# A change to a kernel

A Trainium2 kernel in raw Bass. Each change is traced through the code before it is run; then its result is given, and at the end why.

## The inputs

From the reference program:

~~~python
D_MODEL = 1024
BATCH = 1
SEQ = 2048
DEPTH = 1
CHUNK = 64
D_MIX = D_MODEL
ATTN_WIDTH = D_MIX // 2
HEAD_DIM = 64
N_HEADS = ATTN_WIDTH // HEAD_DIM
N_KV_HEADS = 2
GQA_GROUP = N_HEADS // N_KV_HEADS
WINDOW = 128
WINDOW_CHUNKS = WINDOW // CHUNK
ROPE_THETA = 500000.0
ROPE_DIM = HEAD_DIM // 4
POOL_WIDTH = D_MIX - ATTN_WIDTH
POOL_WINDOWS = (2, 4, 8, 16)
POOL_GROUP = POOL_WIDTH // len(POOL_WINDOWS)
KV_WIDTH = N_KV_HEADS * HEAD_DIM
IN_COLS = ATTN_WIDTH + 2 * KV_WIDTH + POOL_WIDTH
N_EXPERTS = 128
EXPERT_DIM = 256
TOP_K = 8
N_EXPERT_GROUPS = 8
TOPK_GROUPS = 4
ROUTED_SCALE = 2.5
SHARED_DIM = EXPERT_DIM
EXPERT_BLOCK = 128
EPS = 1e-6
N_MOD = 6
kernel_name = "hybrid_swa_sink_pool_moe_adaln_block"
_drawn_inputs = setup_inputs
def setup_inputs(seed: int = 0) -> dict:
    key = jax.random.key(seed)
    ks = jax.random.split(key, 24)
    nrm = lambda k, shape, s: jax.random.normal(k, shape, jnp.float32) * s
    L, D, E, F = DEPTH, D_MODEL, N_EXPERTS, EXPERT_DIM
    x = nrm(ks[0], (BATCH, SEQ, D), 1.0)
    c = nrm(ks[1], (BATCH, D), 1.0)
    offs = jax.random.randint(ks[2], (BATCH, 1), 0, 4096, dtype=jnp.int32)
    positions = (offs + jnp.arange(SEQ, dtype=jnp.int32)[None, :]).astype(jnp.int32)
    return {
        "x": x,
        "c": c,
        "positions": positions,
        "ada_w": nrm(ks[3], (L, D, N_MOD * D), 0.5 * D ** -0.5),
        "ada_b": nrm(ks[4], (L, N_MOD * D), 0.02),
        "norm1_g": 1.0 + nrm(ks[5], (L, D), 0.02),
        "w_in": nrm(ks[6], (L, D, IN_COLS), D ** -0.5),
        "attn_sinks": nrm(ks[7], (L, N_HEADS), 0.5),
        "pool_w": nrm(ks[8], (L, len(POOL_WINDOWS), POOL_GROUP, POOL_GROUP), POOL_GROUP ** -0.5),
        "pool_scale": 1.0 + nrm(ks[9], (L, POOL_WIDTH), 0.1),
        "w_out": nrm(ks[10], (L, D_MIX, D), D_MIX ** -0.5),
        "norm2_g": 1.0 + nrm(ks[11], (L, D), 0.02),
        "w_router": nrm(ks[12], (L, D, E), D ** -0.5),
        "router_bias": nrm(ks[13], (L, E), 0.01),
        "w_gate_e": nrm(ks[14], (L, E, D, F), D ** -0.5),
        "w_up_e": nrm(ks[15], (L, E, D, F), D ** -0.5),
        "w_down_e": nrm(ks[16], (L, E, F, D), F ** -0.5),
        "w_sh_gate": nrm(ks[17], (L, D, SHARED_DIM), D ** -0.5),
        "w_sh_up": nrm(ks[18], (L, D, SHARED_DIM), D ** -0.5),
        "w_sh_down": nrm(ks[19], (L, SHARED_DIM, D), SHARED_DIM ** -0.5),
        "final_g": 1.0 + nrm(ks[20], (D,), 0.02),
    }
def setup_inputs(seed=0):
    import zlib
    import numpy as np
    out = dict(_drawn_inputs(seed))
    spreads = {}
    factors = {'norm1_g': 3.485, 'attn_sinks': 200.0, 'final_g': 26.835}
    for name, (base, spread) in spreads.items():
        noise = np.random.default_rng([zlib.crc32(name.encode()), seed]).standard_normal(out[name].shape)
        drawn = base * np.exp(spread * noise) if base else spread * noise
        out[name] = __import__('jax').numpy.asarray(drawn.astype(out[name].dtype))
    for name, factor in factors.items():
        out[name] = (out[name] * factor).astype(out[name].dtype)
    return out
~~~

## The kernel

This version passes the check below. Parts that the changes do not touch are left out, as marked.

~~~python
import concourse.bass as bass
from concourse import mybir
from contextlib import ExitStack
import numpy as np
P = 128
T = 2048
D = 1024
KD = D // P
NT = T // P
HD = 64
NH = 8
QW = NH * HD
# ... lines 13 to 32 left out
DVE_PER_TILE = 40
# ... lines 34 to 44 left out
EDGE = 16
# ... lines 46 to 83 left out
    def link(self, ins):
        ins.then_inc(self.sem, 1)
        self.n += 1
        self.wait()
# ... lines 88 to 92 left out
def build(nc, A, out):
# ... lines 94 to 97 left out
    with ctx:
# ... lines 99 to 111 left out
        ident = C("ident")
# ... lines 113 to 118 left out
        A1, B1, A2, B2 = (arena[:, 20480 + n * D:20480 + (n + 1) * D] for n in range(4))
# ... lines 120 to 129 left out
        S = arena[:, 33792:44672]
# ... lines 131 to 138 left out
        xin = take(D)
        xn = xin
# ... lines 141 to 175 left out
        mod_b = arena[:, 38912:40448].rearrange("p (q n) -> p q n", q=3)
# ... lines 177 to 179 left out
        gain = arena[:, 41472:41984]
        smallc = sb("smallc", [P, 256])
        col = lambda n, w=1: smallc[:, n:n + w]
        ssq1, v1, l1, y1, t1, r1 = (col(n) for n in range(6))
# ... lines 184 to 197 left out
        recb = sb("recb", [P, 4], i32)
        tab = arena[0:1, 46208:46208 + NTABS * P].bitcast(i32)
        nu_i = sb("nu_i", [1, 1], i32)
        rec = sb("rec", [P, UNROLL, 2], i32)
# ... lines 202 to 217 stand in the diff
            w_g w_u w_d v_cg a_cd xg_r0 xg_r1 xg_r2 xg_r3 xg_used gu_done eg_done h_ready hT_p hT_a xgT_a xgT_v y_done y_v added
            f_add f_in0 f_in1 f_in2 f_in3 f_in4 f_sq f_v f_ln f_y f_out f_st f_g f_go f_ch""".split()
        s = {n: sem(n) for n in names}
        def W8(eng, name, val):
# ... lines 222 to 224 left out
        def settle(eng):
            eng.sem_inc(s["settled"], 1)
        def ok(j):
            return not isinstance(j, int) or 0 <= j < NT
        def tiles(eng, step, chain=None, per_tile=0, between={}):
            for i in range(-2, 2):
                step(i)
                if i in between:
                    between[i]()
            if chain:
                n0 = chain.n
            with eng.Fori(2, 14) as i:
                if chain:
                    chain.base, chain.n = eng.snap(i * per_tile + (n0 - 2 * per_tile)), 0
                step(i)
                if chain:
                    assert chain.n == per_tile, ("per tile", chain.n)
            if chain:
                chain.base, chain.n = 0, n0 + 12 * per_tile
            for i in range(14, 18):
                step(i)
                if i in between:
                    between[i]()
# ... lines 248 to 294 left out
        def _(sp):
            sp.dma_start(smallc[:, 0:KD], A["c"][0, :].rearrange("(k p) -> p k", p=P)).then_inc(s["c_vec"], 16)
            sp.dma_start(sinkb[:, :], A["attn_sinks"][0:1, :].to_broadcast([P, NH])).then_inc(s["c_pos"], 16)
            sp.dma_start(pos_i[:, :], A["positions"][0, :].rearrange("(t p) -> p t", p=P)).then_inc(s["c_pos"], 16)
            sp.dma_start(xin, A["x"][0][0:P, :]).then_inc(s["s_xin"], 16)
# ... lines 300 to 306 left out
            sp.dma_start(cst[:, b1:NCONST], A["consts"][:, b1:NCONST]).then_inc(s["c_cst"], 16)
            for m in range(NPC):
                piece(m)
            sp.dma_start(cst[:, 0:b0], A["consts"][:, 0:b0]).then_inc(s["c_cst"], 16)
            w_in = A["w_in"][0].rearrange("(c k p) n -> c p k n", p=P, k=2)
            for c in range(4):
                sp.dma_start(WRAW[:, 2 * c * IN:2 * (c + 1) * IN].rearrange("p (k n) -> p k n", k=2), w_in[c]).then_inc(s[f"c_win{c}"], 16)
            sp.wait_ge(s["v_fill"], 1)
# ... lines 315 to 321 stand in the diff
            sp.dma_start(pscale[:, :], A["pool_scale"][0, :].rearrange("(g d) -> d g", d=P)).then_inc(s["c_wt"], 16)
            sp.dma_start(rbias[:, :], A["router_bias"][0:1, :].to_broadcast([P, E])).then_inc(s["c_rest"], 16)
            sp.dma_start(cst[:, b0:b1], A["consts"][:, b0:b1]).then_inc(s["c_band"], 16)
            sp.wait_ge(s["c_win2"], 16)
            for m in range(KD, KD + NPC):
                piece(m)
            sp.wait_ge(s["z_rec"], 2)
            quarters = rec_tab[0:E * T, :].rearrange("(e h t) a -> h e (t a)", e=E, h=4)
            for n in range(4):
                sp.dma_start(quarters[n], pad_rec).then_inc(s["z_fill"], 16)
            sp.dma_start(rec_tab[E * T:E * T + P, :].rearrange("(p t) a -> p (t a)", p=1), pad_rec[0:1, 0:2 * P]).then_inc(s["z_fill"], 16)
            sp.wait_ge(s["p_xT"], 1)
            sp.dma_start(xin, A["x"][0][P:2 * P, :]).then_inc(s["s_xin"], 16)
# ... lines 335 to 337 left out
            sp.dma_start(wpf, wo[512:1024, :].rearrange("(j p) n -> p j n", p=P)).then_inc(s["c_wp"], 16)
            sp.wait_ge(s["p_xT"], 2)
            sp.dma_start(xin, A["x"][0][2 * P:3 * P, :]).then_inc(s["s_xin"], 16)
# ... lines 341 to 343 left out
            sp.dma_start(w_out[0:HD, 0:4, :], wo[0:256, :].rearrange("(j d) n -> d j n", d=HD)).then_inc(s["c_wo0"], 16)
            sp.dma_start(w_out[HD:P, 0:4, :], wo[256:512, :].rearrange("(j d) n -> d j n", d=HD)).then_inc(s["c_wo0"], 16)
            sp.wait_ge(s["p_pc"], NPIECE)
            sp.dma_start(w_rt, A["w_router"][0].rearrange("(p k) n -> p k n", p=P)).then_inc(s["c_rest"], 16)
            def step(i):
                if ok(i + 2) and not (isinstance(i, int) and i <= 0):
                    W8(sp, "p_xT", i + 2)
                    sp.dma_start(xin, rows(A["x"][0], i + 2)).then_inc(s["s_xin"], 16)
                if ok(i - 1):
                    W8(sp, "v_x1", i)
# ... lines 354 to 356 left out
                if ok(i - 1):
                    W8(sp, "v_h2", i)
# ... lines 359 to 361 left out
                if ok(i):
                    W8(sp, "st_h2", 16 * i)
                    W8(sp, "p_h2T", i)
                    if isinstance(i, int) and i == 0:
                        sp.wait_ge(s["v_fold"], 4)
# ... lines 367 to 394 left out
            def first_rows():
                sp.wait_ge(s["v_xn"], NT)
# ... lines 397 to 403 left out
            def modulation_row():
                sp.wait_ge(s["v_sum"], 3)
                for j in range(2):
                    sp.dma_start(g2_tab[:, 512 * j:512 * (j + 1)], mod_b[64 + 32 * j:65 + 32 * j, 2, :]).then_inc(s["g2_st"], 16)
            def gate2():
# ... lines 409 to 411 left out
                sp.wait_ge(s["g2_st"], 32)
                sp.wait_ge(s["p_wo"], NT)
                sp.dma_start(G2, g2_tab[0:1, :].to_broadcast([P, D])).then_inc(s["g2_ld"], 16)
            tiles(sp, step, between={0: modulation_row, NT - 2: shared_weights, NT - 1: gate2})
# ... lines 416 to 472 left out
            sp.dma_start(FG, A["final_g"].rearrange("(a n) -> a n", a=1).to_broadcast([P, D])).then_inc(s["f_g"], 16)
# ... lines 474 to 479 left out
            for n, (lo, hi) in enumerate(groups):
# ... lines 481 to 487 left out
        def _(g):
            v = pad_rec.rearrange("p (a b c) -> p a b c", b=P, c=2)
            g.iota(v[:, :, :, 0], pattern=[[0, T // P // 4], [1, P]], base=PAD, channel_multiplier=0).then_inc(s["z_rec"], 1)
            g.memset(v[:, :, :, 1], 0).then_inc(s["z_rec"], 1)
            g.wait_ge(s["z_dve"], 1)
            for n in range(2):
                g.dma_start(acc_tab[2 * T + n:2 * T + n + 1, 0:512], zeros).then_inc(s["added"], 16)
            def step(i):
                if ok(i - 2):
                    W8(g, "v_recs", i - 1)
# ... lines 498 to 501 left out
            g.wait_ge(s["z_fill"], 80)
            tiles(g, step)
# ... lines 504 to 509 left out
            g.memset(arena[:, 34816:34816 + AHEAD * D], 0.0).then_inc(s["z_pool"], 1)
# ... lines 511 to 516 left out
            g.wait_ge(s["z_pool"], 1)
# ... lines 518 to 546 left out
            g.sem_inc(s["f_go"], 1)
        @block.scalar
        def _(act):
            ch = Chain(act, s["a_ch"])
            A_ = nc.scalar.activation
            act.wait_ge(s["c_vec"], 16)
            A_(smallc[:, 8:16], smallc[:, 0:8], ACT.Exp, scale=-1.0).then_inc(s["a_c"], 1)
            act.wait_ge(s["v_trig"], 2)
            A_(trig[:, 0], trig[:, 0], ACT.Sin)
            A_(trig[:, 1], trig[:, 1], ACT.Sin).then_inc(s["a_trig"], 1)
            def w_in_high():
                for k in range(KD):
                    act.wait_ge(s[f"c_win{k // 2}"], 16)
                    nc.scalar.copy(WI[:, k * IN:(k + 1) * IN], WRAW[:, k * IN:(k + 1) * IN]).then_inc(s["a_wi"], 1)
            def step(i):
                if ok(i + 1):
                    W8(act, "p_xT", i + 2)
                    A_(xh[:, 0:4, :], B[2].rearrange("p (a b) -> p a b", a=4), ACT.Copy)
                    A_(xh[:, 4:8, :], B[3].rearrange("p (a b) -> p a b", a=4), ACT.Copy).then_inc(s["a_xT"], 1)
                if ok(i - 1):
                    W8(act, "v_x1", i)
                    ch.link(A_(sq, x1, ACT.Square, accum_out=ssq2))
                    act.sem_inc(s["a_sq2"], 1)
                    W8(act, "v_v2", i)
                    ch.link(A_(l2, v2, ACT.Ln))
                    A_(y2, l2, ACT.Exp, scale=-0.5).then_inc(s["a_y2"], 1)
                if ok(i):
                    W8(act, "v_sub", i + 1)
# ... lines 575 to 578 left out
                if ok(i + 2):
                    W8(act, "s_xin", 16 * i + 48)
                    ch.link(A_(sq, xin, ACT.Square, accum_out=ssq1))
                    act.sem_inc(s["a_sq1"], 1)
# ... lines 583 to 588 stand in the diff
                    A_(qk[:, 8:10, :], B[5][:, 0:P].rearrange("p (a b) -> p a b", a=2), ACT.Copy).then_inc(s["a_qk"], 1)
                if ok(i):
                    W8(act, "p_bd", i + 1)
                    A_(xh[:, 4:8, :], B[7].rearrange("p (a b) -> p a b", a=4), ACT.Copy).then_inc(s["a_mh"], 1)
                if ok(i + 1):
                    if ok(i):
                        ch.link(A_(uP, uC, ACT.Copy))
                    A_(uC[:, 0:256], B[5][:, 256:512], ACT.Copy)
                    A_(uC[:, 256:512], B[6][:, 0:256], ACT.Copy).then_inc(s["a_u"], 1)
                    if isinstance(i, int) and i == -1:
                        act.wait_ge(s["p_pw"], 1)
                        A_(poolwT, B[7].rearrange("p (a b) -> p a b", a=4), ACT.Copy).then_inc(s["a_pw"], 1)
                    if isinstance(i, int) and i == 0:
                        for j in range(8):
                            act.wait_ge(s["p_po"], j + 1)
                            A_(WHP[:, j // 2, (j % 2) * 512:(j % 2 + 1) * 512], pool_bank(j), ACT.Copy).then_inc(s["a_po"], 1)
                if ok(i - 1):
# ... lines 606 to 615 left out
                    A_(h2T[:, 0:4, :], B[2].rearrange("p (a b) -> p a b", a=4), ACT.Copy)
                    A_(h2T[:, 4:8, :], B[3].rearrange("p (a b) -> p a b", a=4), ACT.Copy).then_inc(s["a_h2T"], 1)
                if ok(i):
                    W8(act, "p_PT", i + 1)
                    A_(PT[:, 0:4, :], B[0].rearrange("p (a b) -> p a b", a=4), ACT.Copy).then_inc(s["a_PT"], 1)
                    if isinstance(i, int) and i == 0:
                        for k in range(2):
                            act.wait_ge(s["v_fold"], k + 1)
                            A_(WHA[:, k, :], waf[:, k, :], ACT.Copy).then_inc(s["a_wh"], 1)
                if ok(i - 1):
# ... lines 626 to 629 left out
                    W8(act, "v_mask", i - 1)
                    A_(scores, B[6][:, 0:E], ACT.Exp, scale=-1.0).then_inc(s["a_rt"], 1)
                if ok(i):
                    W8(act, "p_pv", i + 1)
                    A_(xh[:, 0:2, :], B[0][:, 0:256].rearrange("p (a b) -> p a b", a=2), ACT.Copy)
                    A_(mixf[:, 2:4, :], B[0][:, 256:512].rearrange("p (a b) -> p a b", a=2), ACT.Copy).then_inc(s["a_aT"], 1)
                if ok(i + 1):
                    if ok(i):
                        ch.link(A_(vE[HD:P, :], vC[HD:P, :], ACT.Copy))
                    A_(vE[0:HD, :], B[5][0:HD, P:2 * P], ACT.Copy)
                    A_(vC, B[5][:, P:2 * P], ACT.Copy).then_inc(s["a_v"], 1)
                if ok(i + 1):
                    W8(act, "p_qkT", i + 2)
                    A_(qT, B[6].rearrange("p (a b) -> p a b", a=4), ACT.Copy)
                    if ok(i):
                        ch.link(A_(kb[:, HD:P], kb[:, 3 * HD:4 * HD], ACT.Copy))
                    A_(kb[:, P:2 * P], B[7][:, 0:P], ACT.Copy)
                    A_(kb[:, 0:HD], B[7][:, 0:HD], ACT.Copy).then_inc(s["a_qkT"], 1)
# ... lines 648 to 651 left out
            def shared_hidden(j):
                act.wait_ge(s["sh_hp"], j + 1)
                W8(act, "sh_y", j - 1)
                A_(hTs[j % 2], hidden_bank(j).rearrange("p (a b) -> p a b", a=2), ACT.Copy).then_inc(s["sh_hT"], 1)
            w_in_high()
            act.wait_ge(s["v_wo"], 1)
            tiles(act, step, ch, ACT_PER_TILE)
# ... lines 659 to 666 left out
            def rows_upper():
                A_(xTm[:, 0:4, :], B[2].rearrange("p (a b) -> p a b", a=4), ACT.Copy).then_inc(s["xgT_a"], 1)
            def hidden_T():
                A_(hT, B[6][:, 0:F].rearrange("p (a b) -> p a b", a=2), ACT.Copy).then_inc(s["hT_a"], 1)
# ... lines 671 to 702 left out
            for n, (lo, hi) in enumerate(groups):
# ... lines 704 to 713 left out
        def _(v):
            ch = Chain(v, s["v_ch"])
            V = nc.vector
            link = ch.link
            V.memset(zeros, 0.0).then_inc(s["z_dve"], 1)
            V.memset(gain, 1.0)
            V.memset(mod_b, 0.0).then_inc(s["v_fill"], 1)
            v.wait_ge(s["c_vec"], 16)
# ... lines 722 to 725 left out
            V.tensor_copy(cb, smallc[:, 8:16].unsqueeze(2).to_broadcast([P, KD, P])).then_inc(s["v_cb"], 1)
            v.wait_ge(s["c_pos"], 32)
            v.wait_ge(s["c_cst"], 32)
            link(V.tensor_copy(col(192, NT), pos_i[:, :]))
            ang = trig[:, 1]
            link(V.tensor_tensor(trig[:, 1], col(192, NT).unsqueeze(2).to_broadcast([P, NT, ROT]),
                                 C("inv").unsqueeze(1).to_broadcast([P, NT, ROT]), ALU.mult))
# ... lines 733 to 743 left out
            V.tensor_scalar(turns, turns, LIM, -LIM, ALU.min, ALU.max).then_inc(s["v_trig"], 1)
            V.tensor_scalar(ang, ang, LIM, -LIM, ALU.min, ALU.max).then_inc(s["v_trig"], 1)
            V.tensor_scalar(tri16, C("iota"), C("tok")[:, 0:1], None, ALU.is_gt).then_inc(s["v_c16"], 1)
            V.memset(ones16, 1.0).then_inc(s["v_c16"], 1)
            V.tensor_copy(toki[:, :], C("tok"))
            v.wait_ge(s["a_trig"], 1)
            link(V.tensor_scalar(trig[:, 1, :, 0:8], trig[:, 1, :, 0:8], -1.0, None, ALU.mult))
            V.memset(vE, 0.0)
            V.memset(kb, 0.0)
            link(V.tensor_scalar(base, C("iota"), float(T), None, ALU.mult))
# ... lines 754 to 761 stand in the diff
                    add = V.scalar_tensor_tensor(out=mod_b[gained, q], in0=mod_b[gained, q], scalar=1.0, in1=gain[gained, :], op0=ALU.add, op1=ALU.mult)
                add.then_inc(s["v_sum"], 1)
# ... lines 764 to 780 stand in the diff
                v.wait_ge(s["z_fill"], 80)
                v.wait_ge(s["added"], 32)
            def rstd_begin(ssq, vv, ready, n):
                W8(v, ready[0], n)
                V.tensor_scalar(vv, ssq, 1.0 / D, EPS, ALU.mult, ALU.add).then_inc(s[ready[1]], 1)
            def rstd_end(vv, y, t, r, ready, got, n):
                W8(v, got, n)
                W8(v, ready, n)
                link(V.tensor_tensor(t, y, y, ALU.mult))
# ... lines 790 to 795 stand in the diff
                V.tensor_tensor(hbs.rearrange("t (k p) -> t p k", k=2), egs.rearrange("t (p k) -> t p k", k=2),
                                shared_bank(j)[:, F:2 * F].rearrange("t (p k) -> t p k", k=2), ALU.mult).then_inc(s["sh_h"], 1)
            def shared_out(j):
                v.wait_ge(s["sh_y"], j + 1)
                W8(v, "sh_st", 16 * (j - 1))
                if j == 0:
                    v.wait_ge(s["g2_ld"], 16)
                V.tensor_tensor(yss[j % 2][:, 0:512], B[4], G2[:, 0:512], ALU.mult)
                V.tensor_tensor(yss[j % 2][:, 512:1024], B[5], G2[:, 512:1024], ALU.mult).then_inc(s["sh_ys"], 1)
            def shared(j):
                shared_gated(j)
                shared_out(j - 1)
            def next_rows(i):
                if ok(i + 2):
                    rstd_end(v1, y1, t1, r1, "v_v1", "a_y1", i + 3)
                    W8(v, "p_xT", i + 2)
                    link(V.scalar_tensor_tensor(out=xn, in0=xin, scalar=r1, in1=A1, op0=ALU.mult, op1=ALU.mult))
                    V.tensor_tensor(xn, xn, B1, ALU.add).then_inc(s["v_xn"], 1)
            def attention_low(i):
                W8(v, "a_aT", i + 1)
                V.tensor_tensor(xl[:, 0:2, :], B[0][:, 0:256].rearrange("p (a b) -> p a b", a=2), xhf[:, 0:2, :], ALU.subtract).then_inc(s["v_al"], 1)
            def step(i):
                last_tile = isinstance(i, int) and i == NT
                if ok(i - 1):
# ... lines 820 to 822 left out
                    V.tensor_tensor(x1[:, 512:1024], B[5], xres[:, 512:1024], ALU.add).then_inc(s["v_x1"], 1)
                if ok(i + 1):
                    W8(v, "a_xT", i + 2)
                    V.tensor_tensor(xl[:, 0:4, :], B[2].rearrange("p (a b) -> p a b", a=4), xhf[:, 0:4, :], ALU.subtract)
                    V.tensor_tensor(xl[:, 4:8, :], B[3].rearrange("p (a b) -> p a b", a=4), xhf[:, 4:8, :], ALU.subtract).then_inc(s["v_xl"], 1)
                if ok(i):
# ... lines 829 to 836 left out
                    V.tensor_scalar(sneg, smax, -1.0, None, ALU.mult).then_inc(s["v_sub"], 1)
                    if isinstance(i, int) and i == 0:
                        v.wait_ge(s["c_wt"], 16)
                        v.wait_ge(s["c_wp"], 16)
                        for g_ in range(NPG):
                            V.scalar_tensor_tensor(out=wpf[:, g_, :], in0=wpf[:, g_, :], scalar=pscale[:, g_:g_ + 1], in1=G1, op0=ALU.mult, op1=ALU.mult).then_inc(s["v_sc"], 1)
                if ok(i - 1):
                    rstd_begin(ssq2, v2, ("a_sq2", "v_v2"), i)
# ... lines 845 to 847 left out
                if ok(i - 2):
                    W8(v, "p_rk", i - 1)
                    link(V.tensor_tensor(rk, B[6][:, 0:E], base, ALU.add))
                    V.tensor_tensor(base, base, B[6][:, E:2 * E], ALU.add).then_inc(s["v_rank"], 1)
                if ok(i - 2):
                    W8(v, "st_rec", 128 * (i - 2))
                    link(V.tensor_tensor(tmp, oh, rk.unsqueeze(1).to_broadcast([P, TOPK, E]), ALU.mult))
# ... lines 855 to 858 left out
                    V.tensor_copy(recs[:, :, 0].bitcast(i32), tk.to_broadcast([P, TOPK])).then_inc(s["v_recs"], 1)
                if ok(i - 1):
                    rstd_end(v2, y2, t2, r2, "v_v2", "a_y2", i)
                    W8(v, "v_x1", i)
                    W8(v, "st_x1", 16 * i)
                    W8(v, "st_hT", 16 * (i - 1))
                    link(V.scalar_tensor_tensor(out=tmpf, in0=x1, scalar=r2, in1=A2, op0=ALU.mult, op1=ALU.mult))
                    V.tensor_tensor(h2.rearrange("t (k p) -> t p k", k=KD), tmpf.rearrange("t (p k) -> t p k", k=KD),
# ... lines 867 to 873 stand in the diff
                    link(V.tensor_tensor(sden, sden, sexp, ALU.add))
                    link(V.reciprocal(sinv, sden))
                    V.tensor_tensor(sc, sc, sinv.unsqueeze(2).to_broadcast([P, NH, P]), ALU.mult).then_inc(s["v_P"], 1)
                if isinstance(i, int) and i == -1:
                    next_rows(i)
                if ok(i + 1):
# ... lines 880 to 883 left out
                    V.tensor_tensor(ropeA, qk[:, :, 0:ROT], cosv.to_broadcast([P, NH + 2, ROT]), ALU.mult)
                    V.tensor_tensor(ropeB[:, :, 0:8], qk[:, :, 8:16], sinv_[:, :, 0:8].to_broadcast([P, NH + 2, 8]), ALU.mult)
                    link(V.tensor_tensor(ropeB[:, :, 8:16], qk[:, :, 0:8], sinv_[:, :, 8:16].to_broadcast([P, NH + 2, 8]), ALU.mult))
                    V.tensor_tensor(qk[:, :, 0:ROT], ropeA, ropeB, ALU.add).then_inc(s["v_rope"], 1)
                if ok(i):
                    W8(v, "a_mh", i + 1)
                    V.tensor_tensor(xl[:, 4:8, :], B[7].rearrange("p (a b) -> p a b", a=4), xhf[:, 4:8, :], ALU.subtract).then_inc(s["v_ml"], 1)
                if isinstance(i, int) and i == 0:
                    for j in range(8):
                        v.wait_ge(s["a_po"], j + 1)
                        ns = slice((j % 2) * 512, (j % 2 + 1) * 512)
                        V.tensor_tensor(WLP[:, j // 2, ns], pool_bank(j), WHP[:, j // 2, ns].bitcast(f32), ALU.subtract).then_inc(s["v_po"], 1)
                    v.wait_ge(s["c_wo0"], 32)
                    for k in range(2):
                        V.tensor_tensor(waf[:, k, :], w_out[:, k, :], G1, ALU.mult).then_inc(s["v_fold"], 1)
                if isinstance(i, int) and i == NT - 1:
                    shared_gated(1)
                if ok(i):
                    W8(v, "p_PT", i + 1)
                    V.tensor_copy(PT[:, 4:8, :], B[1].rearrange("p (a b) -> p a b", a=4)).then_inc(s["v_PT"], 1)
                if isinstance(i, int) and i == 0:
                    for k in range(2, 4):
                        V.tensor_tensor(w_out[:, k, :], w_out[:, k, :], G1, ALU.mult).then_inc(s["v_fold"], 1)
                    for k in range(2):
                        v.wait_ge(s["a_wh"], k + 1)
# ... lines 909 to 915 stand in the diff
                if last_tile:
                    shared_out(1)
                    shared_gated(3)
                    shared_out(2)
                    shared(4)
                if ok(i - 1):
                    W8(v, "a_rt", i)
                    W8(v, "c_rest", 32)
# ... lines 924 to 937 left out
                    link(V.tensor_tensor(gsel, C("iotag").unsqueeze(2).to_broadcast([P, NG, TOPG]),
                                         gif[:, 0:TOPG].unsqueeze(1).to_broadcast([P, NG, TOPG]), ALU.is_equal))
# ... lines 940 to 942 left out
                    link(V.tensor_tensor(cv, cv, gm.unsqueeze(2).to_broadcast([P, NG, GE]), ALU.mult))
                    link(V.tensor_tensor(cv, cv, gneg.unsqueeze(2).to_broadcast([P, NG, GE]), ALU.add))
                    settle(v)
                    if last_tile:
                        shared(5)
# ... lines 948 to 953 left out
                    V.tensor_tensor(mask16, choice, repl, ALU.not_equal).then_inc(s["v_c16"], 1)
                    link(V.tensor_copy(eif, ei[:, :]))
                    if isinstance(i, int) and i == 1:
                        v.wait_ge(s["g2_st"], 32)
                    W8(v, "st_hT", 16 * i)
                    link(V.tensor_tensor(oh, C("iota").unsqueeze(1).to_broadcast([P, TOPK, E]),
                                         eif.unsqueeze(2).to_broadcast([P, TOPK, E]), ALU.is_equal))
                    link(V.tensor_tensor(tmp, oh, scores.unsqueeze(1).to_broadcast([P, TOPK, E]), ALU.mult))
                    link(V.tensor_reduce(s8, tmp, AX.X, ALU.add))
                    link(V.tensor_reduce(wsum, s8, AX.X, ALU.add))
                    link(V.reciprocal(winv, wsum))
                    link(V.tensor_scalar(s8, s8, winv, ROUTED_SCALE, ALU.mult, ALU.mult))
                    v.sem_inc(s["v_mask"], 1)
# ... lines 967 to 973 stand in the diff
            link(V.tensor_scalar(nsub, cnt, 1.0 / SUB, 63.0 / 128, ALU.mult, ALU.add))
            link(V.tensor_scalar(nsub, nsub, MAGIC, None, ALU.add))
            link(V.tensor_scalar(nsub, nsub, -MAGIC, 1.0, ALU.add, ALU.max))
            link(V.memset(sg[:, 0:E], 1.0))
            link(V.tensor_tensor_scan(cum, sg[:, 0:E], nsub, 0.0, ALU.mult, ALU.add))
            total, units, first, slot, lc, lq, last, diag = gs[:, 0:1], gs[:, 1:2], gm8[:, 0:4], gm[:, 0:4], gneg[:, 0:4], m8[:, 0:4], eif[:, 0:1], s8[:, 0:1]
            for n in range(4):
                link(V.tensor_tensor(le, cum, C("sub")[:, n:n + 1].to_broadcast([P, E]), ALU.is_le))
# ... lines 982 to 987 left out
            shared(8)
# ... lines 989 to 995 left out
            link(V.tensor_tensor(sg[:, 0:E], cum, ident, ALU.mult))
# ... lines 997 to 1004 left out
            shared(9)
# ... lines 1006 to 1008 left out
            shared(10)
            v.wait_ge(s["e_rec"], 64)
            for h in range(2):
                hs = slice(h * SUB, (h + 1) * SUB)
# ... lines 1013 to 1015 left out
            shared(11)
# ... lines 1017 to 1022 left out
            v.sem_inc(s["y_v"], 1)
# ... lines 1024 to 1038 left out
            shared(12)
            gu_copy(0, 0)
            for j in range(13, NT):
                shared(j)
# ... lines 1043 to 1104 left out
        def _(pe):
            mm, tr = nc.tensor.matmul, nc.tensor.transpose
            pe.wait_ge(s["v_cb"], 1)
            def piece(m, bank):
                k = m % KD
                pe.wait_ge(s[f"c_pc{m % NPC}"], 16 * (m // NPC + 1))
                for j in range(4):
                    last = mm(bank[32 * j:32 * j + 32, :], cb[:, k, 32 * j:32 * j + 32], pieces[m % NPC][:, 512 * j:512 * (j + 1)],
                              start=(k == 0), stop=(k == KD - 1))
                last.then_inc(s["p_pc"], 1)
            def spread(q, banks, rows=4):
# ... lines 1116 to 1128 stand in the diff
                        piece(m, B[0])
                if i == 0:
                    for m in ((16, 17, 18, 19, 20), (21, 22), (23,))[n]:
                        piece(m, B[2])
            gu_view = lambda w: w.rearrange("p (a n) -> p a n", a=2)[:, :, 0:F]
            def shared_gate_up(j, ks):
                bank = shared_bank(j)
                for k in ks:
                    last = mm(bank, xTs[j % 4][:, k, :], gu_view(arena[:, SHS * EW + k * F:SHS * EW + k * F + GUW]), start=(k == 0), stop=(k == KD - 1))
# ... lines 1138 to 1142 left out
            def shared_hidden(j):
                pe.wait_ge(s["sh_h"], j + 1)
                for k in range(2):
                    last = tr(hidden_bank(j)[:, k * P:(k + 1) * P], hbs[:, k * P:(k + 1) * P], ident)
# ... lines 1147 to 1149 left out
            def shared_down(j):
                pe.wait_ge(s["sh_hT"], j + 1)
                W8(pe, "sh_ys", j)
                W8(pe, "v_x1", NT)
                for c in range(2):
                    for k in range(2):
                        at = SHS * EW + GUW + k * D + c * 512
                        last = mm(B[4 + c], hTs[j % 2][:, k, :], arena[:, at:at + 512], start=(k == 0), stop=(k == 1))
                last.then_inc(s["sh_y"], 1)
            def shared(j):
                shared_begin(j)
                if j:
                    shared_hidden(j - 1)
                shared_end(j)
                if j:
                    shared_down(j - 1)
            def shared_first():
                pe.wait_ge(s["w_g"], 16)
                pe.wait_ge(s["w_u"], 16)
                pe.wait_ge(s["v_x1"], NT - 1)
                shared_begin(0)
                shared_end(0)
                pe.wait_ge(s["v_rank"], NT - 2)
# ... lines 1173 to 1187 left out
            def shared_next():
                shared(5)
                shared(6)
            def pool_weights():
                pe.wait_ge(s["a_pw"], 1)
                pe.wait_ge(s["a_exp"], 1)
                for j in range(8):
                    if j == 3:
                        pe.wait_ge(s["v_ml"], 1)
                    pe.wait_ge(s["v_sc"], j // 2 + 1)
                    W8(pe, "v_po", j - 3)
                    mm(pool_bank(j), poolwT[:, j // 2, :], wpf[:, j // 2, (j % 2) * 512:(j % 2 + 1) * 512],
                       start=True, stop=True).then_inc(s["p_po"], 1)
                pe.wait_ge(s["v_po"], 6)
            def out_pool(i, n):
                cs = slice(n * 512, (n + 1) * 512)
                W8(pe, "a_mh", i + 1)
                if isinstance(i, int) and i == 0:
                    pe.wait_ge(s["v_po"], 8)
                for k in range(4, KD):
                    mm(B[4 + n], xh[:, k, :], WHP[:, k - 4, cs], start=(k == 4), stop=False)
                    mm(B[4 + n], xh[:, k, :], WLP[:, k - 4, cs], start=False, stop=False)
                W8(pe, "v_ml", i + 1)
                for k in range(4, KD):
                    mm(B[4 + n], xl[:, k, :], WHP[:, k - 4, cs], start=False, stop=False)
            def out_attention(i, n):
                cs = slice(n * 512, (n + 1) * 512)
                W8(pe, "a_aT", i + 1)
                if isinstance(i, int) and i == 0:
                    pe.wait_ge(s["v_fold"], 4)
                for k in range(2, 4):
                    mm(B[4 + n], mixf[:, k, :], w_out[:, k, cs], start=False, stop=False)
                if isinstance(i, int) and i == 0:
                    pe.wait_ge(s["a_wh"], 2)
                    pe.wait_ge(s["v_wl"], 2)
                for k in range(2):
                    mm(B[4 + n], xh[:, k, :], WHA[:, k, cs], start=False, stop=False)
                    mm(B[4 + n], xh[:, k, :], WLA[:, k, cs], start=False, stop=False)
                W8(pe, "v_al", i + 1)
                for k in range(2):
                    last = mm(B[4 + n], xl[:, k, :], WHA[:, k, cs], start=False, stop=(k == 1))
                return last
            def transposes(banks, src, name):
                for k in range(KD):
                    last = tr(B[banks[k // 4]][:, (k % 4) * P:(k % 4 + 1) * P], src[:, k * P:(k + 1) * P], ident)
# ... lines 1233 to 1240 stand in the diff
                        pe.wait_ge(s["c_pw"], 16)
                        for g_ in range(NPG):
                            last = tr(B[7][:, g_ * P:(g_ + 1) * P], poolw[:, g_, :], ident)
                        last.then_inc(s["p_pw"], 1)
                    if isinstance(i, int) and i == 0:
                        spread(1, (B[1], B[0]))
# ... lines 1247 to 1253 stand in the diff
                        rs = slice(HD * g_, HD * g_ + HD)
                        for c in range(2):
                            last = mm(B[g_][c * HD:(c + 1) * HD, j * P:(j + 1) * P], qT[rs, j, c * HD:(c + 1) * HD],
                                      kb[rs, c * P:(c + 1) * P], start=True, stop=True)
                    last.then_inc(s["p_sc"], 1)
                if ok(i):
                    W8(pe, "a_u", i + 1)
                    W8(pe, "c_band", 16)
                    for g_ in range(NPG):
                        cs, es = slice(g_ * P, (g_ + 1) * P), slice(g_ * EDGE, (g_ + 1) * EDGE)
                        edge, rest = slice(g_ * P, g_ * P + EDGE), slice(g_ * P + EDGE, (g_ + 1) * P)
                        if isinstance(i, int) and i == 0:
                            mm(B[7][:, rest], uC[:, cs], C("band")[:, rest], start=True, stop=True)
                            last = mm(B[7][:, edge], uC[:, cs], C("band0")[:, es], start=True, stop=True)
                        else:
                            mm(B[7][:, cs], uC[:, cs], C("band")[:, cs], start=True, stop=False)
                            last = mm(B[7][:, g_ * P:g_ * P + NEAR], uP[:, cs], C("bandp")[:, g_ * NEAR:(g_ + 1) * NEAR], start=False, stop=True)
                    last.then_inc(s["p_bd"], 1)
                if ok(i - 2):
                    W8(pe, "v_mask", i - 1)
                    W8(pe, "v_c16", i + 1)
                    W8(pe, "v_rank", i - 2)
                    mm(B[6][:, 0:E], tri16, mask16, start=True, stop=True)
                    mm(B[6][:, E:2 * E], ones16, mask16, start=True, stop=True).then_inc(s["p_rk"], 1)
                if ok(i + 1):
                    W8(pe, "a_xT", i + 2)
# ... lines 1280 to 1285 stand in the diff
                        cs = slice(n * 512, n * 512 + w)
                        for k in range(KD):
                            mm(B[4 + n][:, 0:w], xh[:, k, :], w_hi[:, k, cs], start=(k == 0), stop=False)
                            mm(B[4 + n][:, 0:w], xh[:, k, :], w_lo[:, k, cs], start=False, stop=False)
                        if n == 0:
                            W8(pe, "v_xl", i + 2)
                        for k in range(KD):
                            last = mm(B[4 + n][:, 0:w], xl[:, k, :], w_hi[:, k, cs], start=False, stop=(k == KD - 1))
# ... lines 1294 to 1303 left out
                if ok(i - 1):
                    W8(pe, "v_h2", i)
                    transposes((2, 3), h2, "p_h2T")
                if ok(i):
                    W8(pe, "v_P", i + 1)
                    for h in range(NH):
                        last = tr(B[h // 4][:, (h % 4) * P:(h % 4 + 1) * P], sc[:, h, :], ident)
# ... lines 1311 to 1316 left out
                if ok(i - 1):
                    if isinstance(i, int) and i == NT:
                        shared(4)
                    W8(pe, "a_h2T", i)
                    W8(pe, "c_rest", 32)
                    if ok(i + 1):
                        W8(pe, "a_u", i + 2)
                    W8(pe, "v_rank", i - 1)
                    if isinstance(i, int) and i == NT - 1:
                        pe.wait_ge(s["sh_h"], 2)
                    for k in range(KD):
                        last = mm(B[6][:, 0:E], h2T[:, k, :], w_rt[:, k, :], start=(k == 0), stop=(k == KD - 1))
                    last.then_inc(s["p_rt"], 1)
                if ok(i):
                    W8(pe, "a_PT", i + 1)
                    W8(pe, "v_PT", i + 1)
                    W8(pe, "a_v", i + 1)
                    O = B[0].rearrange("p (a b) -> p a b", a=4)
                    for g_ in range(2):
                        for c, vv in ((0, vE), (1, vC)):
                            last = mm(O[g_ * HD:(g_ + 1) * HD, :, c * HD:(c + 1) * HD], vv[:, g_ * HD:(g_ + 1) * HD],
                                      PT[:, 4 * g_:4 * g_ + 4, c * HD:(c + 1) * HD], start=True, stop=True)
                    last.then_inc(s["p_pv"], 1)
                if ok(i + 1):
                    W8(pe, "v_rope", i + 2)
                    if ok(i):
                        W8(pe, "v_ml", i + 1)
                    else:
                        pe.wait_ge(s["a_pw"], 1)
                    W8(pe, "a_rt", i)
                    W8(pe, "a_u", i + 2)
                    for k in range(4):
                        tr(B[6][:, k * P:(k + 1) * P], qkf[:, k * P:(k + 1) * P], ident)
                    last = tr(B[7][:, 0:P], qkf[:, 4 * P:5 * P], ident)
# ... lines 1351 to 1360 left out
            pe.wait_ge(s["v_wo"], 1)
            tiles(pe, step, between={0: lambda: spread(2, (B[3], B[2]), 2), NT - 1: shared_second, NT: shared_next})
            for j in range(7, 10):
                shared(j)
            pe.wait_ge(s["e_off"], 2)
            for c in range(NTABS):
                row = mm(B[6 if c < 4 else 3][0:1, (c % 4) * P:(c % 4 + 1) * P], offf[:, c:c + 1], ident, start=True, stop=True)
            row.then_inc(s["e_row"], 1)
            for j in range(10, 12):
                shared(j)
            pe.wait_ge(s["e_rf"], 1)
            for k in range(2):
                for n in range(2):
                    last = tr(B[2][:, (2 * k + n) * P:(2 * k + n + 1) * P], RK[:, k, n, :], ident)
            last.then_inc(s["e_rT"], 1)
            for j in range(12, NT):
                shared(j)
# ... lines 1378 to 1384 left out
            def gate_up(n, wa):
                for k in range(KD):
                    mm(B[7][0:SUB, :], xTm[:, k, 0:SUB], wa(k), start=(k == 0), stop=(k == KD - 1))
                    last = mm(B[7][SUB:P, :], xTm[:, k, SUB:P], WBG[n % 2][:, k], start=(k == 0), stop=(k == KD - 1))
                last.then_inc(s["gu_done"], 1)
            def down(c, wa):
                for k in range(2):
                    mm(B[4 + c][0:SUB, :], hT[:, k, 0:SUB], wa(k), start=(k == 0), stop=(k == 1))
                    last = mm(B[4 + c][SUB:P, :], hT[:, k, SUB:P], WBD[:, k * D + c * 512:k * D + (c + 1) * 512], start=(k == 0), stop=(k == 1))
# ... lines 1394 to 1458 left out
~~~

## The check

Each version is built for the chip and then run in the instruction-level simulator with its race detector on. The run must end, and the outputs must be finite and agree with the reference within bounds. A version can fail by a data race, a semaphore race, a deadlock, NaN or inf, wrong values, a read of memory that it has not written, or a refusal by the build. The simulator fills memory that was never written with NaN and refuses most reads of bytes that still belong to an earlier tile. The race detector takes semaphore waits and drains, with what follows from them, as order. Queue order serves between TensorE's matmuls and transposes, except in the row-tile case below; on another engine it does not order a compute instruction's write after an earlier compute instruction's read, whatever the distance. It also counts as data races, when nothing orders them, two engines on one PSUM bank and 32-partition quadrant, reads included; two matmuls from different row tiles of one tiling mode into one bank and quadrant; and two Pool instructions in which different Q7 cores both read or both write the same 16 partitions, the cores being counted from each operand's start partition. A wait on an engine's compute instruction covers its earlier compute instructions. Most reads of SBUF or PSUM bytes last written under another tensor's name are refused, padding included.

## Change 1, to the kernel above

~~~diff
--- before.py
+++ after.py
@@ -202,16 +202,18 @@
         rec_last = sb("rec_last", [P, 2], i32)
         PB = ctx.enter_context(nc.psum_tensor("PB", [P, 8, 512], f32))
         B = [PB[:, n, :] for n in range(8)]
+        def first_bank(n):
+            return B[(1, 6, 5, 4)[n]]
         def pool_bank(j):
             return B[(1, 0, 3, 7)[j % 4]]
         def shared_bank(j):
             return B[5 + j] if j < 2 else B[0 if j % 2 else 7]
         def hidden_bank(j):
             return B[4][:, 0:F] if j == 0 else B[1][:, (j % 2) * F:(j % 2 + 1) * F]
-        names = """c_wt c_cst c_pos c_pc0 c_pc1 c_pc2 c_pc3 c_pc4 c_win0 c_win1 c_win2 c_win3 c_small c_vec c_rest c_bias c_wo0 c_wp c_pw c_band v_fill settled a_wi v_wi v_fold v_xl z_pool z_fill z_rec z_dve
+        names = """c_wt c_cst c_pos c_pc0 c_pc1 c_pc2 c_pc3 c_pc4 c_win0 c_win1 c_win2 c_win3 c_vec c_rest c_bias c_wo0 c_wp c_pw c_band v_fill settled a_wi v_wi v_fold v_xl z_pool z_fill z_rec z_dve
             p_pc p_bc p_xT p_sc p_rk p_proj p_bd p_h2T p_PT p_rt p_pv p_pw p_po p_qkT p_wo
             a_c a_trig a_xT a_exp a_qk a_u a_h2T a_PT a_rt a_v a_aT a_qkT a_sq1 a_y1 a_sq2 a_y2 a_ch
-            v_cb v_sum v_bc v_trig v_wo v_x1 v_sub v_v1 v_v2 v_h2 v_P v_rank v_recs v_rope v_ml v_al v_sc v_po v_wl a_mh a_pw a_po a_wh g2_st g2_ld v_PT v_mask v_xn v_ch v_c16
+            v_cb v_sum bc_out v_trig v_wo v_x1 v_sub v_v1 v_v2 v_h2 v_P v_rank v_recs v_rope v_ml v_al v_sc v_po v_wl a_mh a_pw a_po a_wh g2_st g2_ld v_PT v_mask v_xn v_row0 v_ch v_c16
             s_xin s_xres st_x1 st_h2 st_hT st_rec
             sh_x0 sh_x1 sh_x2 sh_x3 sh_gu sh_eg sh_h sh_hp sh_hT sh_y sh_ys sh_st
             e_off e_row e_tab e_rec e_rf e_rT v_rec v_rec_last
@@ -315,7 +317,7 @@
             for j in range(4):
                 sp.dma_start(mod_b[32 * j:32 * j + 1], ada_b[:, :, j, :]).then_inc(s["c_bias"], 16)
                 src = A["norm2_g"] if j < 2 else A["norm1_g"]
-                sp.dma_start(gain[32 * j:32 * j + 1, :], src[0:1, 512 * (j % 2):512 * (j % 2 + 1)]).then_inc(s["c_small"], 16)
+                sp.dma_start(gain[32 * j:32 * j + 1, :], src[0:1, 512 * (j % 2):512 * (j % 2 + 1)]).then_inc(s["c_bias"], 16)
             for m in range(NPC, KD):
                 piece(m)
             sp.dma_start(poolw, A["pool_w"][0].rearrange("g c d -> c g d")).then_inc(s["c_pw"], 16)
@@ -583,6 +585,12 @@
                     W8(act, "v_v1", i + 3)
                     ch.link(A_(l1, v1, ACT.Ln))
                     A_(y1, l1, ACT.Exp, scale=-0.5).then_inc(s["a_y1"], 1)
+                    if isinstance(i, int) and i == -2:
+                        for n in range(4):
+                            dst = A1 if n < 2 else B1
+                            act.wait_ge(s["p_bc"], n + 1)
+                            act.wait_ge(s["v_row0"], n + 1)
+                            A_(dst[:, (n % 2) * 512:(n % 2 + 1) * 512], first_bank(n), ACT.Copy).then_inc(s["bc_out"], 1)
                 if ok(i + 1):
                     W8(act, "p_proj", i + 2)
                     A_(qk[:, 0:8, :].rearrange("p (j g) d -> p g j d", g=2), B[4].rearrange("p (g j d) -> p g j d", g=2, j=4), ACT.Copy)
@@ -754,8 +762,7 @@
             v.sem_inc(s["v_wo"], 1)
             def modulation_sum(q, acc, gained):
                 v.wait_ge(s["p_pc"], KD * (q + 1))
-                v.wait_ge(s["c_bias"], 64)
-                v.wait_ge(s["c_small"], 64)
+                v.wait_ge(s["c_bias"], 128)
                 add = V.tensor_tensor(mod_b[:, q], acc, mod_b[:, q], ALU.add)
                 if gained:
                     link(add)
@@ -764,17 +771,12 @@
             def modulation_rows(q, banks, dst):
                 for j in range(2 * len(dst)):
                     v.wait_ge(s["p_bc"], 4 * q + j + 1)
-                    V.tensor_copy(dst[j // 2][:, (j % 2) * 512:(j % 2 + 1) * 512], banks[j % len(banks)]).then_inc(s["v_bc"], 1)
+                    V.tensor_copy(dst[j // 2][:, (j % 2) * 512:(j % 2 + 1) * 512], banks[j % len(banks)]).then_inc(s["bc_out"], 1)
             def w_in_low(ks):
                 for k in ks:
                     v.wait_ge(s["a_wi"], k + 1)
                     hi, lo = (WI[:, n * KD * IN + k * IN:n * KD * IN + (k + 1) * IN] for n in range(2))
                     V.tensor_tensor(lo, WRAW[:, k * IN:(k + 1) * IN], hi.bitcast(f32), ALU.subtract).then_inc(s["v_wi"], 1)
-            w_in_low(range(0, 6))
-            modulation_sum(0, B[0], slice(64, 128))
-            modulation_rows(0, (B[1], B[2], B[3], B[4]), (B1, A1))
-            def last_low():
-                w_in_low(range(6, KD))
             def second_third():
                 modulation_sum(1, B[0], None)
                 modulation_rows(1, (B[1], B[0]), (G1, B2))
@@ -790,6 +792,25 @@
                 link(V.tensor_tensor(t, t, vv, ALU.mult))
                 link(V.tensor_scalar(t, t, -0.5, 1.5, ALU.mult, ALU.add))
                 link(V.tensor_tensor(r, t, y, ALU.mult))
+            w_in_low(range(KD))
+            rstd_begin(ssq1, v1, ("a_sq1", "v_v1"), 1)
+            rstd_end(v1, y1, t1, r1, "v_v1", "a_y1", 1)
+            modulation_sum(0, B[0], slice(64, 128))
+            for n in range(4):
+                cs = slice((n % 2) * 512, (n % 2 + 1) * 512)
+                v.wait_ge(s["p_bc"], n + 1)
+                if n < 2:
+                    last = V.scalar_tensor_tensor(out=xn[:, cs], in0=xin[:, cs], scalar=r1, in1=first_bank(n), op0=ALU.mult, op1=ALU.mult)
+                    if n == 1:
+                        link(last)
+                else:
+                    last = V.tensor_tensor(xn[:, cs], xn[:, cs], first_bank(n), ALU.add)
+                if n != 1:
+                    last.then_inc(s["v_row0"], 1)
+                else:
+                    v.sem_inc(s["v_row0"], 1)
+            v.wait_ge(s["v_row0"], 4)
+            v.sem_inc(s["v_xn"], 1)
             def shared_gated(j):
                 v.wait_ge(s["sh_eg"], j + 1)
                 W8(v, "sh_hp", j)
@@ -867,7 +888,7 @@
                                     B2.rearrange("t (p k) -> t p k", k=KD), ALU.add).then_inc(s["v_h2"], 1)
                 if isinstance(i, int) and i == NT - 1:
                     shared_gated(0)
-                if ok(i + 2):
+                if ok(i + 2) and not (isinstance(i, int) and i == -2):
                     rstd_begin(ssq1, v1, ("a_sq1", "v_v1"), i + 3)
                 if ok(i):
                     W8(v, "a_exp", i + 1)
@@ -909,7 +930,7 @@
                         V.tensor_tensor(WLA[:, k, :], waf[:, k, :], WHA[:, k, :].bitcast(f32), ALU.subtract).then_inc(s["v_wl"], 1)
                 if isinstance(i, int) and i == 0:
                     attention_low(i)
-                if not (isinstance(i, int) and i == -1):
+                if not (isinstance(i, int) and i < 0):
                     next_rows(i)
                 if ok(i) and not (isinstance(i, int) and i == 0):
                     attention_low(i)
@@ -967,7 +988,7 @@
             def last_third():
                 modulation_sum(2, B[2], slice(0, 64))
                 modulation_rows(2, (B[3], B[2]), (A2,))
-            tiles(v, step, ch, DVE_PER_TILE, between={-2: last_low, -1: second_third, 0: last_third, NT: lambda: shared(6)})
+            tiles(v, step, ch, DVE_PER_TILE, between={-1: second_third, 0: last_third, NT: lambda: shared(6)})
             shared(7)
             cnt, nsub, cum, le = rk, scores, choice, repl
             link(V.scalar_tensor_tensor(out=cnt, in0=C("iota"), scalar=-float(T), in1=base, op0=ALU.mult, op1=ALU.add))
@@ -1116,13 +1137,15 @@
                 pe.wait_ge(s["v_sum"], q + 1)
                 for j in range(rows):
                     if len(banks) < 4 and j >= 2:
-                        pe.wait_ge(s["v_bc"], 4 * q + j - 1)
+                        pe.wait_ge(s["bc_out"], 4 * q + j - 1)
                     mm(banks[j % len(banks)], ident[:, 32 * j:32 * j + 1].to_broadcast([P, P]), mod_b[:, q],
                        start=True, stop=True).then_inc(s["p_bc"], 1)
             for m in range(KD):
                 piece(m, B[0])
             pe.wait_ge(s["c_cst"], 32)
-            spread(0, (B[1], B[2], B[3], B[4]))
+            pe.wait_ge(s["v_sum"], 1)
+            for n, j in enumerate((2, 3, 0, 1)):
+                mm(first_bank(n), ident[:, 32 * j:32 * j + 1].to_broadcast([P, P]), mod_b[:, 0], start=True, stop=True).then_inc(s["p_bc"], 1)
             def between_products(i, n):
                 if i == -1:
                     for m in ((8, 9, 10, 11), (12, 13), (14, 15))[n]:
@@ -1233,8 +1256,8 @@
                 last.then_inc(s[name], 1)
             def step(i):
                 if ok(i + 1):
-                    if isinstance(i, int) and i in (-1, 1):
-                        pe.wait_ge(s["v_bc"], 4 if i < 0 else 10)
+                    if isinstance(i, int) and i == 1:
+                        pe.wait_ge(s["bc_out"], 10)
                     W8(pe, "v_xn", i + 2)
                     transposes((2, 3), xn, "p_xT")
                     if isinstance(i, int) and i == -1:
@@ -1247,7 +1270,7 @@
                 if ok(i):
                     W8(pe, "a_qkT", i + 1)
                     if isinstance(i, int) and i == 0:
-                        pe.wait_ge(s["v_bc"], 8)
+                        pe.wait_ge(s["bc_out"], 8)
                     settle(pe)
                     for h in range(NH):
                         g_, j = h // 4, h % 4
@@ -1280,6 +1303,7 @@
                     W8(pe, "v_x1", i)
                     if isinstance(i, int) and i == -1:
                         pe.wait_ge(s["v_wi"], KD)
+                        pe.wait_ge(s["bc_out"], 4)
                     for n, w in ((0, 512), (1, 512), (2, 256)):
                         if n == 2:
                             W8(pe, "v_rank", i - 1)
~~~

### Trace

1. Hunks in order.
- Helper `first_bank(n)`, giving banks 1, 6, 5, 4. Names: `c_small` goes, `v_bc` becomes `bc_out`, `v_row0` is new.
- SP: the four `gain` DMAs now increment `c_bias`.
- Scalar, step -2: four copies from `first_bank(n)` into A1 and B1, waiting `p_bc` and `v_row0`, incrementing `bc_out`.
- Vector `modulation_sum`: one wait, `c_bias` 128.
- Vector: `modulation_rows` increments `bc_out`; the six-chunk prologue and `last_low` go.
- Vector: new prologue with all of `w_in_low`, rstd for tile 0, `modulation_sum(0)`, and tile 0's `xn` read straight from PSUM.
- Vector step: `rstd_begin` skips -2, and the later `next_rows` call skips all i < 0. `tiles` loses `last_low`.
- PE: `spread(0, ...)` becomes four matmuls on rows 2, 3, 0, 1. Waits are renamed, the step -1 wait moves to the projection.

2. Row mapping. Do the four matmuls carry the right rows? `modulation_sum(0, B[0], slice(64, 128))` applies (1+scale)·gain to partitions 64 to 127, so rows 2 and 3 are the scale. The old `(B1, A1)` put rows 0, 1 in B1 and rows 2, 3 in A1. New: n=0 is row 2 in bank 1, n=1 row 3 in bank 6, n=2 row 0 in bank 5, n=3 row 1 in bank 4. Scalar uses `A1 if n < 2 else B1` with half `n % 2`, which matches. Vector multiplies for n=0,1 and adds for n=2,3, the same formula as `next_rows`.

3. `c_bias`. Eight DMAs of 16 give 128. The only printed waits ask for the full 128, so no partial sum can satisfy them. The Trainium skill's DMA page warns that an intermediate value does not tell which bytes landed; the full count does. Printed uses of `c_small` and `v_bc` are all replaced; left-out lines cannot be inspected for them.

4. Start-up progress. Could the longer Vector prologue make a cycle? Vector waits `a_wi` up to 8; Scalar runs `w_in_high()` before any wait on Vector's tile work, needing only `c_win0..3`, whose DMAs SP issues before its `v_fill` wait (and `v_fill` is early on Vector). Vector has already done `v.sem_inc(s["v_wo"], 1)`. Scalar at step -2 waits `s_xin` 16*(-2)+48 = 16, which is tile 0's early load, then raises `a_sq1` to 1. Vector's `rstd_begin(..., 1)` raises `v_v1` to 1; Scalar computes Ln and Exp and raises `a_y1` to 1; Vector's `rstd_end` proceeds. `modulation_sum(0)` waits `p_pc` 8, from PE pieces needing only `v_cb` and DMAs. PE then sees `v_sum` 1, issues four matmuls without waiting on evacuation, and `p_bc` reaches 4. Vector raises `v_row0`; only then does Scalar copy. No back edge exists.

5. Vector's tile 0 arithmetic. `xin` is read by Scalar's Square and overwritten through `xn = xin`: `a_sq1` follows a `ch.link`, and Vector waited on it, so both the DMA's write and Scalar's read are ordered. `r1` ends with `link`. n=0 writes columns 0:512, n=1 writes 512:1024 and is linked; that wait covers n=0. n=2 and n=3 then read settled halves. Each instruction has one PSUM input and a [P,1] SBUF scalar, legal under the PSUM page's limit of one PSUM tensor input for VectorE.

6. `v_row0` values. n=0 adds on completion, n=1 adds by `v.sem_inc` after its link wait, n=2 and n=3 add on completion. Can the wait for 2 be met without n=1's read of bank 6? The only other sources of a second count, n=2 and n=3, are issued after the link wait and the `sem_inc`. So value n+1 always implies the n-th read is finished. Vector waits 4 before raising `v_xn` to 1, so all 1024 columns are written before PE's transposes.

7. PSUM pairings. For bank 1: PE write, then `p_bc` 1, Vector read, `v_row0` 1, Scalar read. Banks 6, 5 and 4 follow the same chain, so Vector and Scalar never share a bank at once. Next PE writes: step -1 transposes use banks 2 and 3, which no longer hold rows; `poolw` uses 7. The projection writes 4, 5, 6, after `pe.wait_ge(s["bc_out"], 4)`, placed before the n loop. Bank 1 is next written by `spread(1, (B[1], B[0]))` in step 0, later on the same PE queue. Pieces 8 to 15 reuse bank 0, whose reader finished before `v_sum` 1, which PE waited on. Closed.

8. `bc_out` has two incrementing engines. Can Vector's increments help meet the wait for 4? Vector's first comes in `second_third` after `p_bc` 5, which PE produces in `spread(1)`, after PE's own wait for 4. Scalar's four therefore precede all of Vector's. Within `spread(1)`, j=2 waits 5 and j=3 waits 6, the first and second Vector copies. The score wait 8 is 4+4; step 1's wait 10 is 4+4+2. Counts agree.

9. A1 and B1 changed writer. Vector's first read is `next_rows(-1)`, with no direct wait on `bc_out`. Is there an order? At step -1, `rstd_begin(..., 2)` waits `a_sq1` 2 and `rstd_end` waits `a_y1` 2. Scalar raises both in step -1, after a linked Square issued behind the four copies. A wait on an engine's compute instruction covers its earlier compute instructions, so A1 and B1 are complete. Scalar's own step -1 needs `s_xin` 32, hence `p_xT` 1, hence `v_xn` 1, which is Vector's prologue; no cycle. Vector's step -1 `W8(v, "p_xT", 1)` likewise depends only on PE's transposes.

10. Counts per tile. `v_v1`, `a_sq1`, `a_y1` and `v_xn` still rise once for tile 0: `rstd_begin` is guarded at -2, and `not (i < 0)` drops the -2 call while the separate `i == -1` branch keeps tile 1. So `v_xn` totals 16 for `sp.wait_ge(s["v_xn"], NT)`. Scalar adds no links. Vector adds prologue links, absorbed since `tiles` takes `n0 = chain.n` at run of the code; the asserted body count 40 sees no changed link for i in 2..13.

11. `w_in_low` chunks 6 and 7. Their `v_wi` counts reach 8 before PE's `v_wi` wait. The layouts of WI, WRAW and `pieces` are left out. Each chunk still waits for its `a_wi`. `v1`, `t1`, `y1` reuse in step -1 is behind `a_sq1` 2 and `v_v1` 2.

12. Weighing: no fault was met. The riskiest access is Vector's read of A1/B1 written by Scalar without a direct wait, closed by `a_y1` 2 from a later Scalar instruction; next is the projection over banks 4 to 6, closed by `bc_out` 4. Left-out buffer layouts are the remaining doubt. The forecast is a pass.

Verdict before the run: it passes the check (chance of passing: 86 in 100).

### Result

The version passed the check. It also gave the right result on a Trainium2 chip.

## Why change 1 passed

A near version failed with a data race:

~~~text
PsumBankConflict: PSUM bank conflict (core 0): Activation READ(PB) and the earlier DVE READ(PB) both use PSUM bank 1, partitions 0-31, and nothing orders them: the earlier instruction is DVE instruction #41 and engine Activation is only synchronized with DVE instructions through #40.
[cut]
~~~

From that version to this one (the hunks that bear on the fault; 2 others are left out):

~~~diff
--- before.py
+++ after.py
@@ -211,8 +211,8 @@
         def hidden_bank(j):
             return B[4][:, 0:F] if j == 0 else B[1][:, (j % 2) * F:(j % 2 + 1) * F]
-        names = """c_wt c_cst c_pos c_pc0 c_pc1 c_pc2 c_pc3 c_pc4 c_win0 c_win1 c_win2 c_win3 c_small c_vec c_rest c_bias c_wo0 c_wp c_pw c_band v_fill settled a_wi v_wi v_fold v_xl z_pool z_fill z_rec z_dve
+        names = """c_wt c_cst c_pos c_pc0 c_pc1 c_pc2 c_pc3 c_pc4 c_win0 c_win1 c_win2 c_win3 c_vec c_rest c_bias c_wo0 c_wp c_pw c_band v_fill settled a_wi v_wi v_fold v_xl z_pool z_fill z_rec z_dve
             p_pc p_bc p_xT p_sc p_rk p_proj p_bd p_h2T p_PT p_rt p_pv p_pw p_po p_qkT p_wo
             a_c a_trig a_xT a_exp a_qk a_u a_h2T a_PT a_rt a_v a_aT a_qkT a_sq1 a_y1 a_sq2 a_y2 a_ch
-            v_cb v_sum bc_out v_trig v_wo v_x1 v_sub v_v1 v_v2 v_h2 v_P v_rank v_recs v_rope v_ml v_al v_sc v_po v_wl a_mh a_pw a_po a_wh g2_st g2_ld v_PT v_mask v_xn v_ch v_c16
+            v_cb v_sum bc_out v_trig v_wo v_x1 v_sub v_v1 v_v2 v_h2 v_P v_rank v_recs v_rope v_ml v_al v_sc v_po v_wl a_mh a_pw a_po a_wh g2_st g2_ld v_PT v_mask v_xn v_row0 v_ch v_c16
             s_xin s_xres st_x1 st_h2 st_hT st_rec
             sh_x0 sh_x1 sh_x2 sh_x3 sh_gu sh_eg sh_h sh_hp sh_hT sh_y sh_ys sh_st
@@ -590,4 +590,5 @@
                             dst = A1 if n < 2 else B1
                             act.wait_ge(s["p_bc"], n + 1)
+                            act.wait_ge(s["v_row0"], n + 1)
                             A_(dst[:, (n % 2) * 512:(n % 2 + 1) * 512], first_bank(n), ACT.Copy).then_inc(s["bc_out"], 1)
                 if ok(i + 1):
@@ -806,5 +806,10 @@
                 else:
                     last = V.tensor_tensor(xn[:, cs], xn[:, cs], first_bank(n), ALU.add)
-            last.then_inc(s["v_xn"], 1)
+                if n != 1:
+                    last.then_inc(s["v_row0"], 1)
+                else:
+                    v.sem_inc(s["v_row0"], 1)
+            v.wait_ge(s["v_row0"], 4)
+            v.sem_inc(s["v_xn"], 1)
             def shared_gated(j):
                 v.wait_ge(s["sh_eg"], j + 1)
~~~

The riskiest place is the shared read of the first rows. Vector reads `first_bank(n)` straight from PSUM for `xn`, while Scalar copies the same bank into `A1` or `B1`. Both follow PE's `p_bc`, which orders each reader after the matmul but not the readers against each other.

The rule comes from the check and the PSUM page: two engines on one bank and quadrant conflict, reads included. The page measured ScalarE-read with VectorE-read raising `PSUM_COLLISION`.

The line that keeps it right is `act.wait_ge(s["v_row0"], n + 1)`. Vector raises `v_row0` on completion of n = 0, 2 and 3. For n = 1 `v.sem_inc` raises it after the `link` wait. So each Scalar copy starts after Vector's read of that bank.

The near version had neither that wait nor the increments. Its message names an Activation READ and an earlier DVE READ on bank 1, and `first_bank(0)` is bank 1. Instruction #41 is likely the n = 0 `scalar_tensor_tensor`. The order through #40 likely comes by way of `v_sum`, PE and `p_bc`.

The trace in hindsight. The forecast was right. Steps 6 and 7 decided it: `v_row0` reaches n + 1 only after Vector's n-th read, so banks 1, 6, 5 and 4 pass from PE to Vector to Scalar in turn. One detail of step 5 is false: only n = 0 and 1 take a [P,1] scalar, while n = 2 and 3 are `tensor_tensor` instructions without one; each of the four still has a single PSUM input, so the step's conclusion stands. The recount agrees: `c_bias` 8 × 16 = 128, `bc_out` 4 + 4 + 2 = 10, `v_xn` 1 + 15 = 16.

Step 12 ranked the `A1`/`B1` read as riskiest; the near version's failure was instead in the shared bank reads, which step 7 had closed. Step 11, and step 3's remark on uses of the removed names, rested partly on left-out lines. The pass settles those doubts for this version; the separate chip result was also right.

To carry over. When a copy out of PSUM moves to another engine while the first engine still reads the same bank, check for a semaphore between the two readers, since a shared wait on the PE write orders neither reader against the other.
